# A change to a kernel

A Trainium2 kernel in Tile. Each change is traced through the code before it is run; then its result is given, and at the end why.

## The inputs

From the reference program:

~~~python
D_MODEL = 1024
BATCH = 1
SEQ = 256
DEPTH = 4
N_MIXERS = 3
HEAD_DIM = 64
N_HEADS = D_MODEL // HEAD_DIM
MIX_WIDTH = N_HEADS * HEAD_DIM
ROT_DIM = HEAD_DIM // 4
ROPE_THETA = 500000.0
Q_BLOCK = 128
IDX_HEADS = 8
IDX_DIM = 64
IDX_ROT = IDX_DIM // 4
TOPK_MAX = 256
DSA_BLOCK = 32
FOX_HEADS = N_HEADS
MLA_HEADS = N_HEADS
MLA_NOPE = 64
MLA_ROPE = 32
MLA_V = 64
Q_LORA = 384
KV_LORA = 256
D_FF = 2816
ALPHA = (2.0 * DEPTH) ** 0.25
BETA = (8.0 * DEPTH) ** -0.25
LN_EPS = 1e-5
RMS_EPS = 1e-6
N_DSA = (DEPTH + 2) // 3
N_FOX = (DEPTH + 1) // 3
N_MLA = DEPTH // 3
DSA_IN = 3 * MIX_WIDTH + IDX_HEADS * IDX_DIM + IDX_DIM + IDX_HEADS
FOX_IN = 3 * MIX_WIDTH + FOX_HEADS
MLA_IN = Q_LORA + KV_LORA + MLA_ROPE
DEPTH_2 = 1
ATTN_SCALE = HEAD_DIM ** -0.5
SWA_HEADS = 8
SWA_KV_HEADS = 2
SWA_WINDOW = 128
SWA_Q = SWA_HEADS * HEAD_DIM
SWA_KV = SWA_KV_HEADS * HEAD_DIM
SSM_WIDTH = 512
SSM_GROUP = 16
SSM_GROUPS = SSM_WIDTH // SSM_GROUP
SSM_STATE = 64
DT_MIN = 0.001
def setup_inputs(seed=0):
    out = dict(first_inputs(seed))
    for name, value in second_inputs(seed + 1).items():
        if name != "x":
            out[name + "_2"] = value
    return out
def setup_inputs(seed=0):
    import zlib
    import numpy as np
    out = dict(_drawn_inputs(seed))
    spreads = {}
    factors = {'mla_q_norm_g': 8.0,
     'mla_kv_norm_g': 8.0,
     'norm_mix_2': 5.933,
     'sinks_2': 44.072,
     'lam_re_2': 64.0,
     'lam_im_2': 37.856,
     'log_step_2': 39.736,
     'b_re_2': 54.056,
     'b_im_2': 53.712,
     'c_re_2': 54.224,
     'c_im_2': 53.064,
     'norm_ffn_2': 8.699,
     'norm_final_2': 7.992}
    for name, (base, spread) in spreads.items():
        noise = np.random.default_rng([zlib.crc32(name.encode()), seed]).standard_normal(out[name].shape)
        drawn = base * np.exp(spread * noise) if base else spread * noise
        out[name] = __import__('jax').numpy.asarray(drawn.astype(out[name].dtype))
    for name, factor in factors.items():
        out[name] = (out[name] * factor).astype(out[name].dtype)
    return out
~~~

## The kernel

This version passes the check below. Parts that the changes do not touch are left out, as marked.

~~~python
import math
from contextlib import ExitStack
import numpy as np
import concourse.bass as bass
import concourse.tile as tile
from concourse import mybir
from concourse._compat import with_exitstack
F32 = mybir.dt.float32
F32R = mybir.dt.float32r
AF = mybir.ActivationFunctionType
OP = mybir.AluOpType
AX = mybir.AxisListType
P = 128
S = 256
D = 1024
NT = S // P
# ... lines 17 to 21 left out
RMS_EPS = 1e-6
# ... lines 23 to 26 left out
MLA_SCALE = 96 ** -0.5
N_ALIBI = 16
PI = math.pi
N_PIECE = 8
# ... lines 31 to 37 stand in the diff
        self.v, self.t = None, INF
    def put(self, v, t):
        self.v, self.t = v, t
class Piece:
    pass
class Chunk:
    def __init__(self, m, npieces, kpp, width, x, post):
        self.m, self.kpp, self.width, self.x, self.post = m, kpp, width, x, post
        self.pieces, self.acc = [None] * npieces, {}
    def run(self, T, a=0, b=None):
        m, n = self.m, len(self.pieces)
        b = n if b is None else b
        if a == 0:
            self.acc[T] = m.bank("acc")
        for i in range(a, b):
            p = self.pieces[i] = self.pieces[i] or m.take()
            for k in range(self.kpp):
# ... lines 55 to 57 left out
                m.mm3(self.acc[T].v[:, :self.width], x, m.cols(p, k * self.width, self.width), kt == 0, kt == n * self.kpp - 1)
            if T == 1:
                m.release(p)
            if i == n - 1:
                self.post(T, self.acc[T], m.pe_done())
# ... lines 63 to 66 left out
class Model:
# ... lines 68 to 70 left out
        self.sb = pool("sb")
        self.pp = pool("pp", space=bass.MemoryType.PSUM)
        self.dr = pool("dr", space=bass.MemoryType.DRAM)
        self.n = 0
        self.at = {"pe": 0.0, "act": 0.0, "dve": 0.0, "pool": 0.0, "dma": 0.0}
        self.load = dict(self.at)
# ... lines 77 to 80 left out
    def spawn(self, gen, ready=0.0, late=0):
        th = {"gen": gen, "ready": ready, "done": False, "busy": False, "late": late}
        self.threads.append(th)
        self.threads.sort(key=lambda t: t["late"])
        return th
# ... lines 86 to 104 left out
    def wait(self, t):
        while self.at["pe"] < t:
            r, _, th = min([(self.ready(th), i, th) for i, th in enumerate(self.threads)] + [(INF, -1, None)], key=lambda x: x[:2])
# ... lines 108 to 113 left out
    def need(self, later):
        while later.t >= INF:
            r, _, th = min(((self.ready(th), i, th) for i, th in enumerate(self.threads)), key=lambda x: x[:2])
# ... lines 117 to 121 left out
    def join(self, th):
        while not th["done"]:
            r, _, t2 = min(((self.ready(t), i, t) for i, t in enumerate(self.threads)), key=lambda x: x[:2])
            assert r < INF, "nothing sets this"
            self.at["pe"] = max(self.at["pe"], r)
            self.step(t2)
    def run_on(self, engine, cost, after):
        t = max(self.at[engine], after) + cost
        self.at[engine] = t
        self.load[engine] = max(self.load[engine], self.at["pe"]) + cost
        return t + 60.0
    def pe(self, cost):
        self.at["pe"] += cost
    def pe_done(self):
        return self.at["pe"] + 180.0
    @staticmethod
    def width(ap):
        n = 1
        for d in ap.shape[1:]:
            n *= d
        return n
    def A(self, out, in_, func, after=0.0, **kw):
        self.nc.scalar.activation(out, in_, func, **kw)
        return self.run_on("act", 60.0 + 0.833 * self.width(out), after)
    def V(self, fn, out, *a, after=0.0, fast=False, **kw):
        getattr(self.nc.vector, fn)(out, *a, **kw)
        return self.run_on("dve", 70.0 + (0.52 if fast else 1.04) * self.width(out), after)
    def dma(self, queue, out, in_, after=0.0, cost=1000.0):
        queue.dma_start(out, in_)
        return max(self.at["pe"], after) + 2500.0 + cost
# ... lines 152 to 154 left out
    def const(self, shape, base, dt=F32):
        n = self.name(base)
        return self.sb.tile(shape, dt, tag=n, name=n, bufs=1)
    def tile(self, shape, tag, bufs, dt=F32):
        return self.sb.tile(shape, dt, tag=tag, name=self.name(tag), bufs=bufs)
    def g(self, shape, dt=F32):
        return self.tile(shape, "g", N_G, dt)
    def wk(self, shape, dt=F32):
        return self.tile(shape, "wk", N_W, dt)
    def pc(self, shape, dt=F32):
        return self.tile(shape, "pc", N_PC, dt)
    def h(self, shape, dt=F32):
        return self.tile(shape, "h", N_H, dt)
    def small(self, w=16):
        return self.tile([P, 16], "small", 16)[:, :w]
    def bank(self, tag):
        free = self.banks[tag]
        while not free or min(free) > self.at["pe"]:
            if free:
                self.wait(min(free))
            else:
                r, _, th = min(((self.ready(t), i, t) for i, t in enumerate(self.threads)), key=lambda x: x[:2])
                assert r < INF, "no bank"
                self.at["pe"] = max(self.at["pe"], r)
                self.step(th)
        free.remove(min(free))
        b = Later()
        b.put(self.pp.tile([P, 512], F32, tag=tag, name=self.name("ps"), bufs={"y": 4, "acc": 2, "tr": 2}[tag]), 0.0)
        b.tag = tag
        return b
    def free(self, bank, t):
        self.banks[bank.tag].append(t)
    def can(self, tag, n=1):
        f = sorted(self.banks[tag])
        return f[n - 1] if len(f) >= n else INF
    def load_const(self, key, shape):
        t = self.const(shape, key)
        self.nc.scalar.dma_start(t, self.ap[key])
        return t
    @staticmethod
    def bcast(ap, width):
# ... lines 196 to 202 stand in the diff
    def take(self):
        p = self.pieces[self.taken]
        self.taken += 1
        return p
    def stream(self):
        while self.n_split < len(self.plan) and self.n_split < len(self.released) + N_PIECE:
            while self.n_raw < len(self.plan) and self.n_raw < self.n_split + N_RAW:
                ap = self.plan[self.n_raw]
                p = Piece()
                p.w = ap.shape[1]
                p.raw = self.tile([P, 1024], "raw", N_RAW)
                self.nc.sync.dma_start(p.raw[:, :p.w], ap)
                t = max(self.at["dma"], self.pieces[self.n_raw - N_RAW].t if self.n_raw >= N_RAW else 0.0) + p.w * 512 / 340.0
                self.at["dma"] = t
                p.t_raw = t + 2200.0
                self.pieces.append(p)
# ... lines 219 to 221 left out
            p.hi = self.tile([P, 1024], "whi", N_PIECE, F32R)
            p.lo = self.tile([P, 1024], "wlo", N_PIECE, F32R)
            t = self.A(p.hi[:, :p.w], p.raw[:, :p.w], AF.Copy, after=after)
            p.t = self.V("tensor_tensor", p.lo[:, :p.w], p.raw[:, :p.w], p.hi[:, :p.w].bitcast(F32), op=OP.subtract, after=t)
            self.n_split += 1
    def release(self, p):
        self.released.append(self.pe_done())
        self.stream()
    def cols(self, p, c, n):
        return p.hi[:, c:c + n], p.lo[:, c:c + n]
    def mm3(self, acc, x, w, start, stop):
# ... lines 233 to 236 left out
        self.pe(3 * (acc.shape[1] / 2.4 + 2.5))
    def split(self, hi, lo, src, after):
        t = self.A(hi, src, AF.Copy, after=after)
        return self.V("tensor_tensor", lo, src, hi.bitcast(F32), op=OP.subtract, after=t)
# ... lines 241 to 247 stand in the diff
    def tiles(ap):
        return ap.rearrange("p (a q)->p a q", q=P)
    def xT(self, x, T, fut, halves):
        hi = self.tile([P, 8, P], f"xh{T}", 1, F32R)
        lo = self.tile([P, 8, P], f"xl{T}", 1, F32R)
        for q in range(2):
            yield halves[q]
            b = self.transposes([x[:, (4 * q + i) * P:(4 * q + i + 1) * P] for i in range(4)])
            t = self.split(hi[:, 4 * q:4 * q + 4], lo[:, 4 * q:4 * q + 4], self.tiles(b.v), self.pe_done())
            self.free(b, t)
            for i in range(4 * q, 4 * q + 4):
                fut[i].put((hi[:, i], lo[:, i]), t)
    def spawn_xT(self, x, T, halves):
        fut = [Later() for _ in range(8)]
        self.spawn(self.xT(x, T, fut, halves), halves[0])
        return fut
    def rows(self, T, y, x, pieces, first, last, free=None):
        free = T == 1 if free is None else free
        last_x = len(x) - 1
        order = [(k, n) for k in range(len(x)) for n in range(2)]
        if last:
            order = [(k, n) for k in range(len(x) - 2) for n in range(2)]
            order += [(k, n) for n in range(2) for k in range(len(x) - 2, len(x))]
        for k, n in order:
# ... lines 272 to 285 left out
    def gains(self, *aps):
        gb = self.tile([P, 2, 1024], "gb", 1)
# ... lines 288 to 298 left out
    def layer_norm(self, x, y, gb, c_y, T):
        V = self.V
        r = self.tile([P, 1024], "r", 2)
        st, mv = self.small(12), self.small(2)
# ... lines 303 to 323 left out
    def start(self, a, b, most=N_PIECE):
        cut = min(len(b.pieces), most - len(a.pieces))
# ... lines 326 to 331 left out
    def ffn(self, x, xf, f, ln, then=None):
        gb = self.gains(ln[0], ln[1])
        y, aT, act = [None, None], {}, {}
        def turn(c, T, a, fut):
# ... lines 336 to 338 left out
            hi, lo = act[c]
# ... lines 340 to 367 left out
        for T in range(2):
# ... lines 369 to 374 left out
    def turn8(self, nat, fut, n=4):
# ... lines 376 to 382 left out
    def spawn_turn8(self, nat, ready, n=4):
# ... lines 384 to 386 left out
    def put_rope(self, dst, src, T, after, scaled=False):
        n = src.shape[1]
        cc, ss = (self.rope[:, T, 1 if scaled else 0, j] for j in range(2))
        t = self.tile([P, 2, 8, 16], "rt", 1)
        a, b = t[:, 0, :n], t[:, 1, :n]
        bc = lambda v, w: v.rearrange("p (o w)->p o w", o=1).to_broadcast([P, n, w])
        V = self.V
# ... lines 394 to 397 left out
    def attend(self, T, n, q, k, v, bias, scale, o_tag, ot, o0, out, sink=None, gate=None, acts=False):
        W = P * (T + 1)
        per = 512 // W
        groups = [list(range(g0, min(n, g0 + 2 * per))) for g0 in range(0, n, 2 * per)]
        st = {"O": None, "next": 0, "pv": 0}
# ... lines 403 to 405 left out
        def group(gi, grp):
# ... lines 407 to 465 left out
            O = st["O"].v
# ... lines 467 to 487 left out
        gb = self.gains(ln[0], ln[1])
        held = [None] * 8
        xs, fs = [], []
        for T in range(2):
# ... lines 492 to 532 left out
        nc, V, A = self.nc, self.V, self.A
        nat, kin = ([self.g([P, n, 64]) for _ in range(2)] for n in (8, 2))
# ... lines 535 to 591 left out
        for T in range(2):
# ... lines 593 to 620 left out
    def fox(self, xf, j):
        nc, V, A = self.nc, self.V, self.A
# ... lines 623 to 627 left out
        z = [self.tile([P, 32], "zf", 8) for _ in range(2)]
# ... lines 629 to 631 left out
            e, u, w, l, f = (self.tile([P, 32], "zf", 8) for _ in range(5))
# ... lines 633 to 680 left out
        def go(half):
            cks = []
            def fetch():
                yield lambda: cum.t
                for pr in range(4):
                    t = self.pc([P, 2, S])
                    src = ckd[8 * half + 2 * pr:8 * half + 2 * pr + 2]
# ... lines 688 to 719 left out
    def mla(self, xf, j):
        nc, V, A = self.nc, self.V, self.A
# ... lines 722 to 728 left out
            t = self.tile([P, 2, 4, 32], "rt", 1)
# ... lines 730 to 735 left out
        one = lambda v: v.rearrange("p (o d)->p o d", o=1)
        read = [Later(), Later()]
        lat = [[Later() for _ in range(5)] for _ in range(2)]
        st = [None, None]
        kr = [self.tile([P, 32], "kr", 2) for _ in range(2)]
        def turn(T, c, src, t):
            yield lambda: max(t, read[T].t, self.can("tr"))
            a0, m = (0, 3) if c == 0 else (3, 2)
            if st[T] is None:
                st[T] = [self.tile([P, 8, P], f"x{z}{T}", 1, F32R) for z in "hl"]
            hi, lo = st[T]
# ... lines 747 to 751 left out
        def post_d(c, T, acc, t):
            w, gn = ((384, gq), (256, gk))[c]
            src, ss = self.g([P, 512]), self.small(1)
            if c == 1:
                read[T].put(True, t)
            t1 = A(src[:, :w], acc.v[:, :w], AF.Square, accum_out=ss, after=t)
            if c == 1:
                rot(one(kr[T]), one(acc.v[:, 256:288]), T, t)
            rs, t1 = self.rsqrt(ss, 1.0 / w, RMS_EPS, t1)
            t1 = V("scalar_tensor_tensor", src[:, :w], acc.v[:, :w], rs, gn[:, :w], op0=OP.mult, op1=OP.mult, after=t1)
# ... lines 762 to 774 left out
        for c in range(4):
            qT, kT, vn = ([Later(), Later()] for _ in range(3))
            def post_q(T, acc, t, qT=qT):
                nat = self.g([P, 4, 96])
                av = acc.v[:, :384].rearrange("p (h d)->p h d", d=96)
                t1 = A(nat[:, :, :64], av[:, :, :64], AF.Copy, after=t)
                t1 = max(t1, rot(nat[:, :, 64:], av[:, :, 64:], T, t))
                self.free(acc, t1)
                self.spawn(turn4(nat, qT[T], t1), lambda: 0.0)
            def post_k(T, acc, t, kT=kT, vn=vn):
                nat, v = self.g([P, 4, 96]), self.pc([P, 4, 64])
                av = acc.v.rearrange("p (h d)->p h d", d=128)
                t1 = A(nat[:, :, :64], av[:, :, :64], AF.Copy, after=t)
                t1 = max(t1, V("tensor_copy", nat[:, :, 64:], one(kr[T]).to_broadcast([P, 4, 32])))
# ... lines 789 to 794 left out
            def view(l, f):
                r = Later()
                if l.t < INF:
                    r.put(f(l.v), l.t)
                return r
            for T in range(2):
                W = P * (T + 1)
                self.attend(T, 4, lambda i, T=T, qT=qT: view(qT[T], lambda v: v[:96, i]),
                            lambda i, t, kT=kT: view(kT[t], lambda v: v[:96, i]),
                            lambda i, t, vn=vn: view(vn[t], lambda v: v[:, i]),
                            lambda i, W=W: (self.mask[:, S - W:], 0.0), MLA_SCALE, "y" if c < 2 else "acc", ot[T], 2 * c, oT[T])
        return oT
    def rms(self, x, gain, after=0.0):
# ... lines 808 to 810 left out
        cs = [slice(512 * n, 512 * n + 512) for n in range(2)]
        return h, [self.V("scalar_tensor_tensor", h[:, c], x[:, c], rs, gn, op0=OP.mult, op1=OP.mult, after=t) for c, gn in zip(cs, gain)]
    def cmul(self, o, a, b, t, conj=False):
        V = self.V
        V("tensor_tensor", o[0], a[0], b[0], op=OP.mult)
        V("tensor_tensor", t, a[1], b[1], op=OP.mult)
        V("tensor_tensor", o[0], o[0], t, op=OP.add if conj else OP.subtract)
        V("tensor_tensor", o[1], a[1], b[0], op=OP.mult)
        V("tensor_tensor", t, a[0], b[1], op=OP.mult)
# ... lines 820 to 836 stand in the diff
    def along(v, w):
        return v.rearrange("p (j o)->p j o", o=1).to_broadcast([P, 16, w])
    def ssm_tables(self):
        nc, V, A, p16, bc = self.nc, self.V, self.A, self.p16, self.along
# ... lines 841 to 853 stand in the diff
        V("tensor_scalar_add", k, k, -big)
        c1, c2 = 6.28125, 0.0019350051879882812
        V("scalar_tensor_tensor", r, k, -c1, th, op0=mult, op1=add)
        V("scalar_tensor_tensor", r, k, -c2, r, op0=mult, op1=add)
        V("scalar_tensor_tensor", r, k, -(2 * PI - c1 - c2), r, op0=mult, op1=add)
        edge = 3.1415925
        V("tensor_scalar", r, r, edge, -edge, op0=OP.min, op1=OP.max)
        e1 = p16(), p16()
        A(e1[1], r, AF.Sin)
# ... lines 863 to 891 stand in the diff
            yield from self.cmuls([b[:, :, m:2 * m] for b in base], [b[:, :, 0:m] for b in base], w, scr[:, :, :m])
# ... lines 893 to 1024 stand in the diff
        for c in range(4):
            self.plan += win(c)
        for c, key in ((4, "w_o_swa"), (6, "w_o_moba"), (8, None)):
# ... lines 1028 to 1039 left out
    def residual(self, x, y):
        for n in range(2):
            c = slice(512 * n, 512 * n + 512)
            t = self.V("tensor_tensor", x[:, c], y[n].v, x[:, c], op=OP.add, after=y[n].done)
            self.free(y[n], t)
        return x, t
    def enter(self):
        gain = [self.g([P, 512]) for _ in range(2)]
# ... lines 1048 to 1053 left out
    def second(self, x, xf):
        nc, V, A, ap = self.nc, self.V, self.A, self.ap
        xs = lambda T, k: xf[T][k]
        sk = self.tile([P, 2, 8], "sink", 1)
        nc.gpsimd.dma_start(sk[:, 0], self.bcast(ap["sinks"], 8))
# ... lines 1059 to 1081 stand in the diff
            t1 = A(kd[:, :, 0], av, AF.Copy, after=t)
            t1 = max(t1, V("tensor_copy", kd[:, :, 1], av, after=t))
            t2 = A(vn, acc.v[:, 256:], AF.Copy)
            self.free(acc, max(t1, t2))
            v[T].put(vn, t2)
            self.spawn(self.turn8(kd.rearrange("p h a d->p (h a d)"), kT[T]), t1)
# ... lines 1088 to 1090 left out
        self.spawn(self.ssm(uT, gelu), lambda: 0.0, 1)
        oT, ot = self.outputs()
        for m in range(2):
            self.qkv_chunk(xf, 0, False, qT[m]).both()
            for T in range(2):
                W = P * (T + 1)
                def bias(i, m=m, W=W):
                    t = self.h([P, S])
                    e = A(t[:, :W], dist[:, m, S - W:], AF.Copy, scale=-(2.0 ** (-8.0 * (8 * m + i + 1) / N_ALIBI)))
                    return t[:, :W], e
                def key(i, t, m=m):
                    r = Later()
                    if kT[t].t < INF:
                        r.put(kT[t].v[64 * (i % 2):64 * (i % 2) + 64, 2 * m + i // 4], kT[t].t)
# ... lines 1105 to 1109 left out
        done = [0.0, 0.0]
# ... lines 1111 to 1135 left out
        def glu():
            out = [[Later() for _ in range(4)] for _ in range(2)]
            zz = [self.g([P, 512]) for _ in range(2)]
            def turn(T, t):
                yield t
                b = self.transposes([zz[T][:, a * P:(a + 1) * P] for a in range(4)])
                hi, lo = self.g([P, 4, P], F32R), self.g([P, 4, P], F32R)
# ... lines 1143 to 1165 left out
        gb = self.gains(ap["norm_ffn"])
# ... lines 1167 to 1170 left out
        for T in range(2):
# ... lines 1172 to 1177 left out
    def ffn2(self, x, xf):
        nc, V, A, ap = self.nc, self.V, self.A, self.ap
# ... lines 1180 to 1183 left out
        def turn(c, T, a, fut, t):
            yield t
            b = self.transposes([a[:, i * P:(i + 1) * P] for i in range(4)])
            hi, lo = self.g([P, 4, P], F32R), self.g([P, 4, P], F32R)
# ... lines 1188 to 1210 left out
        for T in range(2):
# ... lines 1212 to 1217 left out
def tile_model(ctx: ExitStack, tc: tile.TileContext, ap, layers=range(DEPTH), second=True):
    nc = tc.nc
    m = Model(ctx, tc, ap)
    layers = list(layers)
    if MANUAL:
        ctx.enter_context(tc.manual_schedule())
    for i in layers:
# ... lines 1225 to 1228 left out
    if second:
# ... lines 1230 to 1232 left out
    for T in range(2):
        t = m.tile([P, 1024], f"x{T}", 1)
        nc.sync.dma_start(t, ap["x"][T * P:(T + 1) * P])
        x.append(t)
    m.stream()
    xf = [m.spawn_xT(x[T], T, [4000.0 + 1500.0 * T] * 2) for T in range(2)]
    if second and not layers:
        m.join(m.spawn(m.ssm_tables()))
        m.join(m.spawn(m.ssm_params()))
# ... lines 1242 to 1263 stand in the diff
        for T in range(2):
            nc.sync.dma_start(ap["out"][T * P:(T + 1) * P], x[T])
    assert m.taken == len(m.plan) and not m.threads
def _k_tiles(w, kpb):
    K, N = w.shape
    return np.ascontiguousarray(w.reshape(K // (P * kpb), kpb, P, N).transpose(0, 2, 1, 3)).reshape(-1, P, kpb * N)
def _chunks(w, cols, kpb):
    if isinstance(cols, int):
        cols = [np.arange(c, c + cols) for c in range(0, w.shape[1], cols)]
    return np.stack([_k_tiles(w[:, c], kpb) for c in cols])
def _pairs(n, half, width):
    return [np.concatenate([np.arange(c, c + width), half + np.arange(c, c + width)]) for c in range(0, n, width)]
def _rope(dim):
    inv = np.float32(ROPE_THETA) ** (-np.arange(0, dim, 2, dtype=np.float32) / np.float32(dim))
    ang = np.arange(S, dtype=np.float32)[:, None] * inv[None, :].astype(np.float32)
    c, s = np.cos(ang), np.sin(ang)
    t = np.stack([np.concatenate([c, c], 1), np.concatenate([-s, s], 1)], 1)
    return t.reshape(NT, P, 2, dim).transpose(1, 0, 2, 3).astype(np.float32)
def _constants():
    q, k = np.arange(P)[:, None] + P, np.arange(S)[None, :]
# ... lines 1284 to 1287 left out
    return {
        "ident": np.eye(P, dtype=np.float32),
# ... lines 1290 to 1295 left out
def _layout(inp):
# ... lines 1297 to 1300 left out
    for i in range(DEPTH):
        for f in ("ffn1", "ffn2"):
            f13.append(_chunks(a[f + "_w13"][i], _pairs(D_FF, D_FF, 256), 2))
            f2.append(_k_tiles(a[f + "_w2"][i], 1))
    o["f13"], o["f2"] = np.stack(f13), np.stack(f2)
    o["ln"] = np.stack([a["ln_g"], a["ln_b"]], 2)
    o["wo"] = np.stack([_k_tiles(w, 1) for w in a["w_out"]])
# ... lines 1308 to 1310 left out
    o["dsa_idx"] = np.stack([_chunks(v, idx, 2) for v in w])
    halves = [c + 512 * h + r(512) for h in range(2) for c in (0, 1024, 2048)]
    o["dsa_qkv"] = np.stack([_chunks(v, halves, 2) for v in w])
    w = a["fox_w_in"]
    vf = [np.concatenate([2048 + 256 * c + r(256), 3072 + 8 * c + r(8)]) for c in range(2)]
    o["fox_vf"] = np.stack([_chunks(v, vf, 2) for v in w])
    o["fox_qk"] = np.stack([_chunks(v, [c + 512 * h + r(512) for h in range(2) for c in (0, 1024)], 2) for v in w])
    o["fox_v1"] = np.stack([_chunks(v, [2560 + r(512)], 2) for v in w])
    o["fox_b_f"] = a["fox_b_f"]
    for c, cols in enumerate((r(384), 384 + r(288))):
        o[f"mla_d{c}"] = np.stack([_k_tiles(v[:, cols], 2) for v in a["mla_w_dqkv"]])
    o["mla_uq"] = np.stack([_chunks(v, 384, 1) for v in a["mla_w_uq"]])
    o["mla_ukv"] = np.stack([_chunks(v, 512, 2)[:, 0] for v in a["mla_w_ukv"]])
    o["mla_q_norm_g"], o["mla_kv_norm_g"] = a["mla_q_norm_g"], a["mla_kv_norm_g"]
    for k in ("norm_mix", "norm_ffn", "sinks"):
        o[k] = a[k + "_2"][0]
    o["norm_final"] = a["norm_final_2"]
    kv = np.concatenate([512 + r(128), 1792 + r(128), 640 + r(128), 1920 + r(128)])
# ... lines 1329 to 1341 stand in the diff
    o["w_out2"] = _k_tiles(a["w_out_2"][0], 1)
    o["ff1"] = _chunks(a["w_ff1_2"][0], 512, 2)
    o["ff2"] = _k_tiles(a["w_ff2_2"][0], 1)
    return {k: np.ascontiguousarray(v) for k, v in o.items()}
def _build(arrays, **kw):
    import concourse.bacc as bacc
    nc = bacc.Bacc("TRN2", target_bir_lowering=False, num_devices=1)
    ap = {k: nc.dram_tensor(f"in_{k}", v.shape, mybir.dt.from_np(v.dtype), kind="ExternalInput").ap() for k, v in arrays.items()}
    ap["out"] = nc.dram_tensor("out_0_dram", (S, D), F32, kind="ExternalOutput").ap()
# ... lines 1351 to 1353 left out
def kernel(**inputs):
    from concourse.bass_utils import run_bass_kernel_spmd
# ... lines 1356 to 1358 left out
    return r.results[0]["out_0_dram"].reshape(1, S, D)
~~~

## The check

Each version is built for the chip and then run in the instruction-level simulator with its race detector on. The run must end, and the outputs must be finite and agree with the reference within bounds. A version can fail by a data race, a semaphore race, a deadlock, NaN or inf, wrong values, a read of memory that it has not written, or a refusal by the build. The simulator fills memory that was never written with NaN and refuses most reads of bytes that still belong to an earlier tile. Tile gives a tile its slot at its first write; tiles of one tag take their slots in the order in which the code first writes them, while other ready work may be reordered; a deadlock over slots is found when the kernel is built. The race detector takes semaphore waits and drains, with what follows from them, as order. Queue order serves between TensorE's matmuls and transposes, except in the row-tile case below; on another engine it does not order a compute instruction's write after an earlier compute instruction's read, whatever the distance. It also counts as data races, when nothing orders them, two engines on one PSUM bank and 32-partition quadrant, reads included; two matmuls from different row tiles of one tiling mode into one bank and quadrant; and two Pool instructions in which different Q7 cores both read or both write the same 16 partitions, the cores being counted from each operand's start partition. A wait on an engine's compute instruction covers its earlier compute instructions. Most reads of SBUF or PSUM bytes last written under another tensor's name are refused, padding included.

## Change 1, to the kernel above

~~~diff
--- before.py
+++ after.py
@@ -31,7 +31,8 @@
 N_RAW = 5
 N_G, N_W, N_H, N_PC = 11, 8, 6, 5
 MANUAL = False
-SPARE = 1200.0
+SPARE = 2500.0
+PAUSE = 4000.0
 INF = 1.0e18
 class Later:
     def __init__(self):
@@ -196,7 +197,8 @@
         return bass.AP(ap.tensor, ap.offset, [[0, P], [1, width]])
     def setup(self):
         self.ident = self.load_const("ident", [P, P])
-        self.mask = self.load_const("mask", [P, S])
+        self.mask = self.tile([P, S], "mask", 1)
+        self.nc.scalar.dma_start(self.mask, self.ap["mask"])
         self.rope = self.load_const("rope", [P, NT, 2, 2, 16])
         self.mh = self.const([P, 1], "mh")
         self.nc.vector.memset(self.mh, -0.5)
@@ -241,7 +243,7 @@
     def transposes(self, srcs):
         b = self.bank("tr")
         for i, v in enumerate(srcs):
-            self.nc.tensor.transpose(b.v[:v.shape[1], i * P:(i + 1) * P], v, self.ident)
+            self.nc.tensor.transpose(b.v[:self.width(v), i * P:(i + 1) * P], v, self.ident)
             self.pe(109.0)
         return b
     @staticmethod
@@ -820,17 +822,19 @@
         return V("tensor_tensor", o[1], o[1], t, op=OP.subtract if conj else OP.add)
     def spare(self):
         return lambda: self.load["dve"] - SPARE
+    def pause(self):
+        return self.at["pe"] + PAUSE
     def cmuls(self, o, a, b, t):
         V = self.V
         V("tensor_tensor", o[0], a[0], b[0], op=OP.mult)
         V("tensor_tensor", t, a[1], b[1], op=OP.mult)
-        yield self.spare()
+        yield self.pause()
         V("tensor_tensor", o[0], o[0], t, op=OP.subtract)
         V("tensor_tensor", o[1], a[1], b[0], op=OP.mult)
-        yield self.spare()
+        yield self.pause()
         V("tensor_tensor", t, a[0], b[1], op=OP.mult)
         V("tensor_tensor", o[1], o[1], t, op=OP.add)
-        yield self.spare()
+        yield self.pause()
     def p16(self):
         return self.tile([P, 16], "p16", 24)
     @staticmethod
@@ -841,13 +845,14 @@
         mult, add = OP.mult, OP.add
         lam = self.tile([P, 3, 16], "lam", 1)
         nc.gpsimd.dma_start(lam, self.ap["ssm_lam"])
-        yield lambda: self.at["pe"] + 4000.0
+        yield self.at["pe"] + 4000.0
         lr, li = lam[:, 0], lam[:, 1]
-        self.mag = self.const([P, 16], "mag")
-        dt, t, k, r, th = p16(), p16(), p16(), p16(), p16()
+        self.decay = self.const([P, 16], "decay")
+        dt, t, k, r, th, mag = p16(), p16(), p16(), p16(), p16(), p16()
         A(dt, lam[:, 2], AF.Exp)
         V("tensor_tensor", t, lr, dt, op=mult)
-        A(self.mag, t, AF.Exp)
+        A(mag, t, AF.Exp)
+        V("tensor_tensor", self.decay, mag, mag, op=mult)
         V("tensor_tensor", th, li, dt, op=mult)
         big = 1.5 * 2.0 ** 23
         V("tensor_scalar", k, th, 1.0 / (2 * PI), big, op0=mult, op1=add)
@@ -863,29 +868,29 @@
         A(t, r, AF.Abs)
         V("tensor_scalar", t, t, -1.0, PI / 2, op0=mult, op1=add)
         A(e1[0], t, AF.Sin)
-        yield self.spare()
-        nr, ni, den, a = p16(), p16(), p16(), p16()
-        V("tensor_tensor", nr, self.mag, e1[0], op=mult)
-        V("tensor_scalar_add", nr, nr, -1.0)
-        V("tensor_tensor", ni, self.mag, e1[1], op=mult)
+        yield self.pause()
+        nr, den, a, s16 = p16(), p16(), p16(), p16()
+        ar, ai, fr, fi = (self.const([P, 16], n) for n in ("ar", "ai", "fr", "fi"))
+        V("tensor_tensor", ar, mag, e1[0], op=mult)
+        V("tensor_scalar_add", nr, ar, -1.0)
+        V("tensor_tensor", ai, mag, e1[1], op=mult)
         V("tensor_tensor", den, lr, lr, op=mult)
         V("tensor_tensor", a, li, li, op=mult)
         V("tensor_tensor", den, den, a, op=add)
         V("reciprocal", den, den)
-        fr, fi = self.const([P, 16], "fr"), self.const([P, 16], "fi")
-        yield self.spare()
-        self.cmul((fr, fi), (nr, ni), (lr, li), a, conj=True)
+        yield self.pause()
+        self.cmul((fr, fi), (nr, ai), (lr, li), a, conj=True)
         V("tensor_tensor", fr, fr, den, op=mult)
         V("tensor_tensor", fi, fi, den, op=mult)
-        self.f = fr, fi
-        yield self.spare()
-        self.tab = self.dr.tile([2, 8, P, 512], F32, tag="tab", name="tab", bufs=1)
-        e = {1: e1}
+        self.a, self.f = (ar, ai), (fr, fi)
+        yield self.pause()
+        self.tab = self.dr.tile([2, P, 16, P], F32, tag="tab", name="tab", bufs=1)
+        e = {1: (p16(), p16())}
+        self.cmul(e[1], e1, e1, s16)
         base = self.wk([P, 16, 32]), self.wk([P, 16, 32])
         V("memset", base[0][:, :, 0:1], 1.0)
         V("memset", base[1][:, :, 0:1], 0.0)
         scr = self.wk([P, 16, 32])
-        s16 = p16()
         m = 1
         while m < 32:
             w = (bc(e[m][0], m), bc(e[m][1], m))
@@ -893,132 +898,166 @@
             e[2 * m] = p16(), p16()
             self.cmul(e[2 * m], e[m], e[m], s16)
             m *= 2
-            yield self.spare()
-        for k in range(1, 8):
-            if 32 * k not in e:
-                hb = 1 << (k.bit_length() - 1)
-                e[32 * k] = p16(), p16()
-                if k == hb:
-                    self.cmul(e[32 * k], e[16 * k], e[16 * k], s16)
-                else:
-                    self.cmul(e[32 * k], e[32 * hb], e[32 * (k - hb)], s16)
-                yield self.spare()
-        for k in range(8):
+            yield self.pause()
+        for h, k in ((32, 32), (32, 64)):
+            e[h + k] = p16(), p16()
+            self.cmul(e[h + k], e[h], e[k], s16)
+        yield self.pause()
+        for k in range(4):
             if k == 0:
                 out = base
             else:
                 out = self.wk([P, 16, 32]), self.wk([P, 16, 32])
                 yield from self.cmuls(out, base, (bc(e[32 * k][0], 32), bc(e[32 * k][1], 32)), scr)
             for part in range(2):
-                nc.gpsimd.dma_start(self.tab[part, k], out[part].rearrange("p j t->p (j t)"))
+                nc.gpsimd.dma_start(self.tab[part, :, :, 32 * k:32 * k + 32], out[part])
     def ssm_params(self):
         nc, V, A = self.nc, self.V, self.A
-        bt = self.wk([P, 2, 16, 16])
+        ar, ai = (self.along(v, 16) for v in self.a)
+        fr, fi = (self.along(v, 16) for v in self.f)
+        self.rec = self.dr.tile([4, 2, P, 512], F32, tag="rec", name="rec", bufs=1)
+        self.direct = [self.tile([P, 2, 2, 2, 32], n, 1) for n in ("mask", "rt")]
+        skip = self.const([P, 8], "skip")
+        nc.gpsimd.dma_start(skip, self.ap["ssm_d"])
+        quad = lambda: self.wk([P, 2, 16, 16])
+        pair = lambda v: (v[:, 0], v[:, 1])
+        bt, ct, b, ab, tmp = quad(), quad(), quad(), quad(), self.wk([P, 16, 16])
         nc.gpsimd.dma_start(bt, self.ap["ssm_b"])
-        bb, tmp = self.wk([P, 2, 16, 16]), self.wk([P, 16, 16])
-        fr, fi = self.f
-        yield lambda: self.at["pe"] + 4000.0
-        yield from self.cmuls((bb[:, 0], bb[:, 1]), (bt[:, 0], bt[:, 1]), (self.along(fr, 16), self.along(fi, 16)), tmp)
-        self.bbT = []
-        for part in range(2):
-            zn = self.wk([P, 16, 2, 16])
-            V("memset", zn, 0.0)
-            for q in range(2):
-                t1 = V("tensor_copy", zn[64 * q:64 * q + 64, :, q], bb[64 * q:64 * q + 64, part])
-            zf = zn.rearrange("p j q h->p (j q h)")
-            yield max(t1, self.at["pe"]) + 12000.0
-            b = self.transposes([zf[:, i * P:(i + 1) * P] for i in range(4)])
-            t4 = self.pc([P, 4, P])
-            t1 = A(t4, self.tiles(b.v), AF.Copy, after=self.pe_done())
-            self.free(b, t1)
-            self.bbT.append(t4)
-        self.cT = []
-        for part in range(2):
-            ct = self.wk([P, 16, 16])
-            nc.gpsimd.dma_start(ct, self.ap["ssm_c"][part])
-            zn = self.pc([P, 16, 2, 16])
-            yield lambda: self.at["pe"] + 4000.0
-            V("memset", zn, 0.0)
-            for q in range(2):
-                V("tensor_scalar", zn[64 * q:64 * q + 64, :, q], ct[64 * q:64 * q + 64], -1.0 if part else 1.0, None, op0=OP.mult)
-            self.cT.append(zn.rearrange("p j q h->p j (q h)"))
-        self.dskip = self.const([P, 4], "dskip")
-        nc.gpsimd.dma_start(self.dskip, self.ap["ssm_d"])
+        nc.gpsimd.dma_start(ct, self.ap["ssm_c"])
+        yield self.at["pe"] + 5000.0
+        yield from self.cmuls(pair(b), pair(bt), (fr, fi), tmp)
+        yield from self.cmuls(pair(ab), pair(b), (ar, ai), tmp)
+        ca, ca2 = bt, quad()
+        yield from self.cmuls(pair(ca), pair(ct), (ar, ai), tmp)
+        yield from self.cmuls(pair(ca2), pair(ca), (ar, ai), tmp)
+        for s in range(4):
+            c4 = slice(4 * s, 4 * s + 4)
+            zb, zc, z0 = self.pc([P, 2, 2, 2, 2, 2, 16]), self.pc([P, 2, 4, 2, 2, 16]), self.pc([P, 2, 4, 2, 16])
+            for z in (zb, zc, z0):
+                V("memset", z, 0.0)
+            yield self.pause()
+            for part in range(2):
+                for q in range(2):
+                    pr = slice(64 * q, 64 * q + 64)
+                    sign = -1.0 if part else 1.0
+                    for i, v in enumerate((ab, b)):
+                        for a in range(2):
+                            V("tensor_copy", zb[pr, part, :, a, i, q], v[pr, part, 4 * s + 2 * a:4 * s + 2 * a + 2])
+                    for i, v in enumerate((ca, ca2)):
+                        V("tensor_scalar", zc[pr, part, :, i, q], v[pr, part, c4], sign, None, op0=OP.mult)
+                    t = V("tensor_scalar", z0[pr, part, :, q], ct[pr, part, c4], sign, None, op0=OP.mult)
+                    yield self.pause()
+            nc.gpsimd.dma_start(self.rec[s, 1], zc.rearrange("p a c t q h -> p (a c t q h)"))
+            zf = zb.rearrange("p r b a t q h -> p r b (a t q h)")
+            yield max(t, self.at["pe"]) + 12000.0
+            bank = self.transposes([zf[:, part, i] for part in range(2) for i in range(2)])
+            bT = self.pc([P, 512])
+            t = A(bT, bank.v, AF.Copy, after=self.pe_done())
+            self.free(bank, t)
+            nc.gpsimd.dma_start(self.rec[s, 0], bT)
+            bank = self.bank("tr")
+            kv = bank.v[:, :128].rearrange("p (b t w) -> p b t w", b=2, t=2)
+            for a in range(2):
+                for i in range(2):
+                    for t0, rows in ((0, slice(64 * a + 32, 64 * a + 64)), (1, slice(64 * a, 64 * a + 64))):
+                        for part in range(2):
+                            w = rows.stop - rows.start
+                            nc.tensor.matmul(kv[64 * a:64 * a + w, i, t0], zf[:, part, i, rows], z0[:, part, 2 * a + i].rearrange("p q h -> p (q h)"),
+                                             start=part == 0, stop=part == 1, tile_position=(0, 64 * a))
+                            self.pe(60.0)
+            t, d = self.pe_done(), self.direct[s // 2][:, s % 2]
+            yield t
+            V("memset", d[:, :, 0], 0.0)
+            V("tensor_copy", d[:, :, 1], kv[:, :, 1], after=t)
+            for a in range(2):
+                t = V("tensor_copy", d[64 * a:64 * a + 32, :, 0], kv[64 * a:64 * a + 32, :, 0])
+            self.free(bank, t)
+            for a in range(2):
+                pr = slice(64 * a, 64 * a + 64)
+                for i in range(2):
+                    v = d[pr, i].rearrange("p t w -> p (t w)")
+                    V("scalar_tensor_tensor", v, self.ident[pr, pr], skip[pr, 2 * s + i:2 * s + i + 1], v, op0=OP.mult, op1=OP.add)
+            yield self.pause()
     def ssm(self, uT, gelu):
         nc, V, A = self.nc, self.V, self.A
-        hi = lo = yb = None
-        def table(s):
-            tb = []
+        TT = lambda o, a, b, op: V("tensor_tensor", o, a, b, op=op)
+        hi = lo = None
+        def load(s):
+            tb, pc = [self.tile([P, 4, P], "tb", 2) for _ in range(2)], [self.pc([P, 512]) for _ in range(2)]
+            for t, src in zip(pc + tb, (self.rec[s, 0], self.rec[s, 1], self.tab[0, :, 4 * s:4 * s + 4], self.tab[1, :, 4 * s:4 * s + 4])):
+                nc.gpsimd.dma_start(t, src)
+            return tb, pc[0].rearrange("p (r b w) -> p r b w", r=2, b=2), pc[1].rearrange("p (r c w) -> p r c w", r=2, c=4), self.at["pe"] + 5000.0
+        now = load(0)
+        for s in range(4):
+            (c, sn), bT, ca, tt = now
+            yield lambda: max(uT.t, tt, self.can("y", 2), self.load["dve"] - SPARE)
+            xb = [self.bank("y") for _ in range(2)]
+            u = uT.v[s // 2]
             for part in range(2):
-                t = self.tile([P, 8, 2, 32], "tb", 2)
-                src = self.tab[part]
-                nc.gpsimd.dma_start(t, bass.AP(src.tensor, src.offset + 64 * s, [[512, P], [512 * P, 8], [1, 64]]))
-                tb.append(t.rearrange("p k j t->p j k t"))
-            return tb, self.at["pe"] + 5000.0
-        tb = table(0)
-        for s in range(8):
-            i = s // 2
-            (c, sn), tt = tb
-            w = f = None
-            TT = lambda o, a, b, op: V("tensor_tensor", o, a, b, op=op)
-            for jj in range(2):
-                j = 2 * s + jj
-                yield lambda: max(uT.t, tt, self.can("y"), self.load["dve"] - SPARE)
-                xb = self.bank("y")
-                pr = slice(32 * (j % 4), 32 * (j % 4) + 32)
-                for part in range(2):
-                    nc.tensor.matmul(xb.v[:, 256 * part:256 * part + 256], self.bbT[part][pr, i], uT.v[i // 2][pr, i % 2],
-                                     start=True, stop=True, tile_position=(32 * (j % 4), 0))
-                    self.pe(432.0)
-                t = self.pe_done()
-                yield lambda: max(t, self.load["dve"] - SPARE)
-                if jj == 0:
-                    w = [self.wk([P, 2, 8, 32]) for _ in range(4)]
-                    f = [v.rearrange("p j k t->p j (k t)") for v in w]
-                xv = [xb.v[:, 256 * part:256 * part + 256].rearrange("p (k t)->p k t", t=32) for part in range(2)]
-                TT(w[0][:, jj], xv[0], c[:, jj], OP.mult)
-                TT(w[1][:, jj], xv[1], sn[:, jj], OP.mult)
-                TT(w[2][:, jj], xv[1], c[:, jj], OP.mult)
-                t = TT(w[3][:, jj], xv[0], sn[:, jj], OP.mult)
-                self.free(xb, t)
-            yield self.spare()
+                for i in range(2):
+                    for a in range(2):
+                        pr = slice(64 * a, 64 * a + 64)
+                        nc.tensor.matmul(xb[a].v[:, 256 * part + 128 * i:256 * part + 128 * i + 128], bT[pr, part, i], u[pr, 2 * (s % 2) + i],
+                                         start=True, stop=True, tile_position=(64 * a, 0))
+                        self.pe(218.0)
+            t = self.pe_done()
+            yield lambda: max(t, self.load["dve"] - SPARE)
+            w = [self.wk([P, 4, P]) for _ in range(4)]
+            for a in range(2):
+                xv = [xb[a].v[:, 256 * part:256 * part + 256].rearrange("p (i n) -> p i n", n=P) for part in range(2)]
+                h = slice(2 * a, 2 * a + 2)
+                TT(w[0][:, h], xv[0], c[:, h], OP.mult)
+                TT(w[1][:, h], xv[1], sn[:, h], OP.mult)
+                TT(w[2][:, h], xv[1], c[:, h], OP.mult)
+                self.free(xb[a], TT(w[3][:, h], xv[0], sn[:, h], OP.mult))
+                yield self.spare()
             TT(w[0], w[0], w[1], OP.add)
             TT(w[2], w[2], w[3], OP.subtract)
             for a, b in ((0, 1), (2, 3)):
                 yield self.spare()
-                for jj in range(2):
-                    m = self.mag[:, 2 * s + jj:2 * s + jj + 1].to_broadcast([P, S])
-                    V("tensor_tensor_scan", f[b][:, jj], m, f[a][:, jj], 0.0, op0=OP.mult, op1=OP.add)
+                for i in range(4):
+                    m = self.decay[:, 4 * s + i:4 * s + i + 1].to_broadcast([P, P])
+                    V("tensor_tensor_scan", w[b][:, i], m, w[a][:, i], 0.0, op0=OP.mult, op1=OP.add)
             yield self.spare()
-            TT(w[0], w[1], c, OP.mult)
-            TT(w[2], w[3], sn, OP.mult)
-            TT(w[0], w[0], w[2], OP.subtract)
+            cut = lambda v: v[:, :, :P - 1]
+            late = lambda v: v[:, :, 1:]
+            for k in (0, 2):
+                V("memset", w[k][:, :, 0:1], 0.0)
+            TT(late(w[0]), cut(w[1]), cut(c), OP.mult)
+            TT(late(w[2]), cut(w[3]), cut(sn), OP.mult)
+            TT(late(w[0]), late(w[0]), late(w[2]), OP.subtract)
             yield self.spare()
-            TT(w[2], w[3], c, OP.mult)
+            TT(late(w[2]), cut(w[3]), cut(c), OP.mult)
             TT(w[1], w[1], sn, OP.mult)
-            t = TT(w[2], w[2], w[1], OP.add)
-            if s < 7:
-                tb = table(s + 1)
-            yield lambda: max(t, self.can("tr") if s % 2 == 0 else 0.0)
+            t = TT(late(w[2]), late(w[2]), cut(w[1]), OP.add)
+            yield lambda: max(t, self.can("tr"))
+            yb = self.bank("tr")
+            yv = yb.v[:, :256].rearrange("p (j t w) -> p j t w", j=4, t=2)
+            for i in range(2):
+                for a in range(2):
+                    pr = slice(64 * a, 64 * a + 64)
+                    o = yb.v[:, 64 * (2 * i + a):64 * (2 * i + a) + 64]
+                    for part in range(2):
+                        nc.tensor.matmul(o, w[2 * part][:, 2 * a + i], ca[:, part, 2 * a + i], start=part == 0, stop=False)
+                        self.pe(109.0)
+                    nc.tensor.matmul(o, u[pr, 2 * (s % 2) + i], self.direct[s // 2][pr, s % 2, i].rearrange("p t w -> p (t w)"),
+                                     start=False, stop=True, tile_position=(64 * a, 0))
+                    self.pe(109.0)
+            t = self.pe_done()
+            if s < 3:
+                now = load(s + 1)
+            yield t
+            ys = self.h([P, 2, P])
+            t = A(ys.rearrange("p t (j w) -> p t j w", j=4), yv.rearrange("p j t w -> p t j w"), AF.Gelu_apprx_tanh, after=t)
+            self.free(yb, t)
+            yield lambda: max(t, self.can("tr"))
+            b = self.transposes([ys[:, k] for k in range(2)])
             if s % 2 == 0:
-                yb = self.bank("tr")
-            for jj in range(2):
-                j = 2 * s + jj
-                q = 32 * (j % 4)
-                for part in range(2):
-                    nc.tensor.matmul(yb.v[q:q + 32, :S], self.cT[part][:, j], f[2 * part][:, jj], start=part == 0, stop=part == 1,
-                                     tile_position=(0, q))
-                    self.pe(250.0)
-            if s % 2 == 1:
-                ys = self.h([P, S])
-                t = V("scalar_tensor_tensor", ys, uT.v[i // 2][:, i % 2], self.dskip[:, i:i + 1], yb.v[:, :S], op0=OP.mult, op1=OP.add,
-                      after=self.pe_done())
-                self.free(yb, t)
-                t = A(ys, ys, AF.Gelu_apprx_tanh, after=t)
-                if i % 2 == 0:
-                    hi, lo = self.g([P, 2, S], F32R), self.g([P, 2, S], F32R)
-                t = self.split(hi[:, i % 2], lo[:, i % 2], ys, t)
-                gelu[i].put((hi[:, i % 2], lo[:, i % 2]), t)
+                hi, lo = self.g([P, 2, S], F32R), self.g([P, 2, S], F32R)
+            turned = lambda v: v[:, s % 2].rearrange("p (n t) -> p t n", t=2)
+            t = self.split(turned(hi), turned(lo), b.v[:, :S].rearrange("p (t n) -> p t n", t=2), self.pe_done())
+            self.free(b, t)
+            gelu[s].put((hi[:, s % 2], lo[:, s % 2]), t)
     def plan_second(self):
         a = self.ap
         win = lambda c: [a["w_in"][c, p] for p in range(4)]
@@ -1059,23 +1098,31 @@
         dist = self.pc([P, 2, S])
         nc.gpsimd.dma_start(dist, ap["dist"])
         uT = Later()
-        ut = [self.g([P, 2, S]) for _ in range(2)]
+        ut = [self.g([P, 4, P]) for _ in range(2)]
+        u2 = self.tile([P, 2, 2, 512], "gb", 1)
         kT, v, qT = ([Later(), Later()] for _ in range(3))
         qT = [qT, [Later(), Later()]]
         gelu = [Later() for _ in range(4)]
-        def turn_u(T, nat, t):
-            yield lambda: max(t, self.can("tr"))
-            b = self.transposes([nat[:, i * P:(i + 1) * P] for i in range(4)])
-            for a in range(2):
-                e = A(ut[a][:, :, T * P:(T + 1) * P], self.tiles(b.v[:, a * 256:a * 256 + 256]), AF.Copy, after=self.pe_done())
-            self.free(b, e)
-            if T == 1:
-                uT.put(ut, e)
+        def turn_u(t):
+            yield t
+            pairs = u2[:, 1].rearrange("p t w -> p (t w)")
+            for half in range(2):
+                t = A(pairs[:, 512 * half:512 * half + 512].rearrange("p (j t w) -> p j t w", t=2, w=32),
+                      u2[:, 0, :, 256 * half:256 * half + 256].rearrange("p t (j w) -> p j t w", w=32), AF.Copy, after=t)
+            yield t
+            for half in range(2):
+                b = self.transposes([self.tiles(pairs)[:, 4 * half + i] for i in range(4)])
+                e = A(ut[half], self.tiles(b.v), AF.Copy, after=self.pe_done())
+                self.free(b, e)
+            uT.put(ut, e)
         def post_u(T, acc, t):
             nat = self.g([P, 512])
             t = A(nat, acc.v, AF.Copy, after=t)
             self.free(acc, t)
-            self.spawn(turn_u(T, nat, t), lambda: 0.0)
+            for k in range(2):
+                t = self.dma(nc.gpsimd, u2[64 * T:64 * T + 64, 0, k], nat[k::2], after=t)
+            if T == 1:
+                self.spawn(turn_u(t), t)
         def post_kv(T, acc, t):
             kd, vn = self.g([P, 4, 2, 64]), self.tile([P, 256], "mv", 2)
             av = acc.v[:, :256].rearrange("p (h d)->p h d", d=64)
@@ -1242,22 +1289,29 @@
         m.threads = []
         then = m.enter()
         xf = [then(x[T], T, [5000.0]) for T in range(2)]
+    tables = None
     for i in layers:
         ln = ap["ln"][i]
         last = i == layers[-1]
-        if second and last:
+        if second and last and not tables:
             tables = m.spawn(m.ssm_tables(), 0.0, 1)
         x, xf = m.ffn(x, xf, 2 * i, ln[0])
+        if last and second:
+            print("tables", m.at["pe"], tables["done"])
+            m.join(tables)
+            print("tables", m.at["pe"])
         oT = (m.dsa, m.fox, m.mla)[i % 3](xf, i // 3)
         x, xf = m.mix_out(x, oT, ln[1])
         then = None
+        if second and i == layers[-2:][0] and not last:
+            tables = m.spawn(m.ssm_tables(), 0.0, 1)
         if second and last:
-            m.join(tables)
             params = m.spawn(m.ssm_params(), 0.0, 1)
             then = m.enter()
         x, xf = m.ffn(x, xf, 2 * i + 1, ln[2], then)
     if second:
         if layers:
+            print("params", m.at["pe"], params["done"])
             m.join(params)
         m.second(x, xf)
     else:
@@ -1329,13 +1383,14 @@
     cols = [768 + r(512), kv, r(512), 1280 + r(512)]
     cols += [2048 + 1024 * g + 512 * n + r(512) for g in (0, 2, 1) for n in range(2)]
     o["w_in"] = _chunks(a["w_in_2"][0], cols, 2)
-    st = lambda v: v.reshape(16, 2, 64).transpose(1, 2, 0).reshape(P, 16)
+    order = [4 * s + 2 * b + c for s in range(4) for c in range(2) for b in range(2)]
+    st = lambda v: v.reshape(16, 2, 64)[order].transpose(1, 2, 0).reshape(P, 16)
     step = np.repeat(a["log_step_2"][0][:, None], 64, 1)
     o["ssm_lam"] = np.stack([st(a["lam_re_2"][0]), st(a["lam_im_2"][0]), st(step)], 1)
-    sb = lambda v: v.reshape(16, 2, 64, 16).transpose(1, 2, 0, 3).reshape(P, 16, 16)
+    sb = lambda v: v.reshape(16, 2, 64, 16)[order].transpose(1, 2, 0, 3).reshape(P, 16, 16)
     o["ssm_b"] = np.stack([sb(a["b_re_2"][0]), sb(a["b_im_2"][0])], 1)
-    o["ssm_c"] = np.stack([sb(a[k][0].transpose(0, 2, 1)) for k in ("c_re_2", "c_im_2")])
-    o["ssm_d"] = a["d_skip_2"][0].reshape(4, P).T
+    o["ssm_c"] = np.stack([sb(a[k][0].transpose(0, 2, 1)) for k in ("c_re_2", "c_im_2")], 1)
+    o["ssm_d"] = np.repeat(a["d_skip_2"][0].reshape(8, 2, 1, 32), 2, 2).reshape(8, P).T
     o["w_glu"] = _chunks(a["w_glu_2"][0], _pairs(512, 512, 256), 2)
     for k in ("w_o_swa", "w_o_ssm", "w_o_moba"):
         o[k] = _k_tiles(a[k + "_2"][0], 1)
~~~

### Trace

1. The diff, hunk by hunk.
- Constants: `SPARE` 2500 and new `PAUSE`; they steer trace order only.
- `setup`: `mask` moves to tag "mask", 1 slot.
- `transposes`: the output partition count comes from `self.width(v)`.
- `cmuls`: yields `pause()`.
- `ssm_tables`: new consts `decay`, `ar`, `ai`; fewer `p16` tiles; DRAM `tab` is [2,P,16,P].
- `ssm_params`: DRAM `rec`; `direct` in tags "mask" and "rt"; `wk` quads; `pc` tiles; matmuls into a "tr" bank.
- `ssm`: 4 trips on token pairs; two "y" banks; `yb` in "tr".
- `second`: `u2` in tag "gb"; DMAs from `nat[k::2]`; new `turn_u`.
- `tile_model`: tables are spawned earlier and joined before the last mixer.
- `_layout`: `order`, `ssm_c`, `ssm_d`.

2. Tables. `e[1]` is `e1` squared. The loop builds e2 to e32, then e64 = e32·e32 and e96 = e32·e64. Blocks k = 0..3 fill columns 0..127 of `tab`, so column n holds the rotation for 2n tokens, and `decay` = mag² matches it. The tag `p16` gets 6+2+4+2+10+4 = 28 tiles on 24 slots. Are the last four short of a slot? `dt`, `t`, `k`, `r`, `th` and `mag` have had their last reads by then, so slots are free. `log_step` × 39.7 is taken to be far negative, as `DT_MIN` suggests. That gives `dt` near 0 and `mag` near 1, which are finite.

3. Shared tags.
- `direct` is 2·2·2·32·4 = 1024 B, `mask` is 256·4 = 1024 B and `rt` is 2·8·16·4 = 1024 B.
- `u2` is 8192 B, equal to `gb`, so nothing grows.
- `ssm_params` is spawned after the last `mix_out`, which follows the mixers that read `mask`.
- Whether `second` reads `self.mask` or takes "rt" lies in lines left out.
- `gains(ap["norm_ffn"])` comes later in the code than the last read of `u2`, the transposes in `turn_u`.

4. Slot counts. `ssm_params` holds `bt`, `ct`, `b`, `ab`, `tmp` and `ca2`, which is 6 of 8 `wk` slots. Five stay through the s loop. Whether `ffn` uses `wk` lies in lines left out. Each trip takes `zb`, `zc`, `z0` and `bT`, 4 of 5 `pc` slots. In `ssm`, `dist` plus 2 plus the next 2 make 5, and `load(s + 1)` is traced after the last reads of `c`, `sn`, `bT` and `ca`. The two "tb" slots therefore free without a cycle.

5. Index trace. `order` maps position 4s+2a+i to pair 4s+2i+a. `pairs` is laid out (j t w), so transposed tile m holds j = 2m + a on partition 64a+32t+w. `u[pr, 2*(s%2)+i]` of half s//2 is tile 2s+i, hence j = 4s+2i+a. For s=0, i=1, a=0 this is j=2 at position 1, and `order[1]` = 2. For s=3, i=1, a=1 it is j=15 at position 15. The rows of `bT` are (a t q h), with `ab` at t=0 and `b` at t=1, giving x = ab·u(2n) + b·u(2n+1). `late`/`cut` shift the state by one pair, with column 0 zeroed. `ca` and `ca2` serve the even and odd outputs. `ssm_d` column 2s+i, partition (a t w), agrees. The arithmetic holds.

6. The `kv` matmuls. K is 128 and the tile position is `(0, 64 * a)`, a column tile that matches the output's start partition. Each group is `start=part == 0, stop=part == 1` and is finished before the next starts. The Trainium skill, "PSUM — Partial Sum Buffer", states that a first matmul clears bits and leaves data, so earlier results survive. The reads are `kv[:, :, 1]`, written on 0..63 and 64..127, and `kv[64 * a:64 * a + 32, :, 0]`, written with w=32. Both are covered. The `scalar_tensor_tensor` takes `ident[pr, pr]`, `skip[pr, ...]` and `v` from the same start partition.

7. The `u2` DMAs. `u2[64 * T:64 * T + 64, 0, k]` ← `nat[k::2]` puts token 128T+2n+k in row 64T+n. Four DMAs cover `u2[:, 0]`, and two copies cover `u2[:, 1]` before the transposes. The partition step of 2 sits in dim 0, from which the DMA takes its partition, and `nat` is fully written. The Trainium skill does not say whether a step of 2 there is accepted, so legality stays open.

8. The `xb` matmuls. K is 64 at `tile_position=(64 * a, 0)`, and the output is `xb[a]`. Row tile 0 writes one bank and row tile 64 writes the other. Four writes of 128 columns fill each bank's 512. `xb = [self.bank("y") for _ in range(2)]` closes this one.

9. The `yb` matmuls. One bank is taken with `yb = self.bank("tr")`. Trip s=0 issues:
- i=0, a=0: two full-array matmuls into columns 0..63, then `matmul(o, u[pr, ...], self.direct[...][pr, ...], tile_position=(64 * a, 0))` from row tile 0, K=64.
- i=0, a=1: two full-array matmuls into columns 64..127, then the K=64 matmul from row tile 64.
- i=1: the same on columns 128..191 and 192..255.

The stationary operand `u[pr, ...]` has 128 columns, so each output spans all four quadrants. Row tiles 0 and 64 of the same 64-row mode thus write one bank and the same quadrants. Is anything ordering them? They are writes by TensorE to disjoint columns of one tile, and the code places no wait or drain between them. Their inputs `u`, `direct`, `w` and `ca` come from DMA, ScalarE and VectorE work that does not depend on this bank. Waits on those inputs therefore carry no order from the earlier matmul. The same skill page says that different row tiles cannot use one bank at the same time and that software must synchronise them. The check excludes such pairs from queue order. Only the two full-array matmuls stand between them, and that is queue order again. The detector could chain order through them, but the stated rule names this pair as a race. It occurs on every trip and every schedule.

10. The tail. The Gelu reads `yb.v[:, :256]`, all written. The two transposes fill 256 columns. `turned` writes (n t) into `hi[:, s % 2]`, covering all 256 tokens before `gelu[s].put`. In `tile_model`, `layers[-2:][0]` is 2, so `tables` is spawned at i=2 and joined at i=3 before `ssm_params` reads `self.a`. The prints run at trace time only.

11. Weighing. Values, written ranges and sizes close on printed lines. A refusal of `nat[k::2]`, or a slot deadlock on "mask", "rt" or `wk`, would come earlier, at the build, but no printed line establishes one. The row-tile pair in `yb` is present on every schedule from s=0, and nothing but queue order separates it. The forecast is a data race on that PSUM bank. A pass remains possible if the full-array matmuls in between count as order.

Verdict before the run: it fails with a data race (chance of passing: 36 in 100).

### Result

The version failed with a data race.

~~~text
PsumBankConflict: PSUM bank conflict (core 0): PE WRITE(ps_4256_19057) and the earlier PE WRITE(ps_4256_19057) both use PSUM bank 2, partitions 0-31, and nothing orders them: the earlier instruction is PE instruction #9900 and engine PE is only synchronized with PE instructions through #9877. PSUM collision: two Tensor Engine matmuls from different row tiles (stationary operands at SBUF partitions 0 and 64, tiling mode 64x128) write the same PSUM bank quadrant (partitions 0-127 and 0-127) without ordering. The PE array runs different row tiles of one tiling mode concurrently; on trn2 this is NRT error 1004 (PSUM_COLLISION) at 4 or more fp32 columns per matmul and silently wrong sums at 1-2 columns.
Prior Instruction I-19060 :  PE Matmult out=[dt.float32@ps_4256_19057_set:[[512, 128], [1, 64]]] in=[dt.float32@mask_3681_16326_set:[[256, 64], [1, 64]], dt.float32@g_4059_18165_set:[[512, 64], [1, 128]]] start_tensor_calc=False stop_tensor_calc=True tile_size=(64, 128) tile_position=(0, 0) 
Current Instruction I-19063 :  PE Matmult out=[dt.float32@ps_4256_19057_set+64:[[512, 128], [1, 64]]] in=[dt.float32@mask_3681_16326_set+16384:[[256, 64], [1, 64]], dt.float32@g_4059_18165_set+32768:[[512, 64], [1, 128]]] start_tensor_calc=False stop_tensor_calc=True tile_size=(64, 128) tile_position=(64, 0) 
~~~

## Trying a fix

Step 9 found it: I-19060 and I-19063 are the K=64 `self.direct` matmuls of a=0 and a=1, row tiles 0 and 64, writing `yb` at columns 0 and 64 of bank 2. The repair gives each `a` its own bank, as `xb` has.

~~~diff
--- before.py
+++ after.py
@@ -1031,11 +1031,10 @@
             TT(w[1], w[1], sn, OP.mult)
             t = TT(late(w[2]), late(w[2]), cut(w[1]), OP.add)
-            yield lambda: max(t, self.can("tr"))
-            yb = self.bank("tr")
-            yv = yb.v[:, :256].rearrange("p (j t w) -> p j t w", j=4, t=2)
+            yield lambda: max(t, self.can("tr", 2))
+            yb = [self.bank("tr") for _ in range(2)]
             for i in range(2):
                 for a in range(2):
                     pr = slice(64 * a, 64 * a + 64)
-                    o = yb.v[:, 64 * (2 * i + a):64 * (2 * i + a) + 64]
+                    o = yb[a].v[:, 64 * i:64 * i + 64]
                     for part in range(2):
                         nc.tensor.matmul(o, w[2 * part][:, 2 * a + i], ca[:, part, 2 * a + i], start=part == 0, stop=False)
@@ -1049,6 +1048,8 @@
             yield t
             ys = self.h([P, 2, P])
-            t = A(ys.rearrange("p t (j w) -> p t j w", j=4), yv.rearrange("p j t w -> p t j w"), AF.Gelu_apprx_tanh, after=t)
-            self.free(yb, t)
+            yo = ys.rearrange("p t (i a w) -> p a i t w", i=2, a=2)
+            for a in range(2):
+                t = A(yo[:, a], yb[a].v[:, :128].rearrange("p (i t w) -> p i t w", i=2, t=2), AF.Gelu_apprx_tanh, after=t)
+                self.free(yb[a], t)
             yield lambda: max(t, self.can("tr"))
             b = self.transposes([ys[:, k] for k in range(2)])
~~~

Each bank now receives row-tile matmuls from one `a` only, and a reused slot waits for the Gelu that read it. The two Gelus fill all 256 columns of `ys` in the old order. New risk: both `tr` banks are held at once, so a left-out holder of one could stall the trace. Hidden faults after I-19063, such as a late read of `mask` or wrong values, weigh more. Chance of passing: 70 in 100.

The patched version passed the check.

The run confirms that separate banks cure the fault for the simulator's check; the patched version was not run on a chip. The program's matmuls are kept, and the Gelu becomes two. The forecast's "from one `a` only" holds within a trip: a later trip may give a bank to the other `a`, after the Gelu read. Given up is a free "tr" bank for other transposes while `yb` is held. The printed code shows no other place to mend.

## Why change 1 failed

The rule comes from the Trainium skill, "PSUM — Partial Sum Buffer": different row tiles cannot use one bank at once, and software must synchronise them. Before the change, `xb` held one 32-row tile's matmuls per bank, and `yb` took K=128 matmuls at column tiles `(0, q)`.

On a chip that page reports error 1004 for such writes at 4 or more fp32 columns, and these have 64. However, the Trainium skill, "TensorE: Matmul & The Clock Gate", measured matmuls starting and ending in order, so an overlap across two full-array matmuls is unsettled (not run).

The trace in hindsight. Step 9 decided it.

The result settles step 11's doubt: the race detector does not count the full-array matmuls in between as order. The failing version built, so `nat[k::2]` (step 7) was accepted by the build, and no slot deadlock arose on "mask", "rt" or `wk`. The patched version passed with these lines unchanged, so they hid no second fault that the check finds.

Step 2 rested on a guess about `log_step`. Steps 3 and 4 rested on left-out lines for the use of `mask`, "rt" and `wk`.

To carry over. When a change adds matmuls with a row `tile_position` such as `(64 * a, 0)`, list the PSUM bank and quadrants each row tile writes. Two row tiles of one mode in one bank and quadrant need separate banks or quadrants, a wait or an explicit drain between them, or a single row tile, as with a full-K matmul over zero-padded operands; the check does not take disjoint columns or other matmuls in between as order.
